# A change to a kernel

A Trainium2 kernel in Tile. Each change is traced through the code before it is run; then its result is given, and at the end why.

## The inputs

From the reference program:

~~~python
D_MODEL = 1024
BATCH = 1
SEQ = 256
DEPTH = 2
HEAD_DIM = 64
NSA_HEADS = 6
NSA_KV_GROUPS = 2
NSA_REP = NSA_HEADS // NSA_KV_GROUPS
N_BRANCH = 3
CMP_LEN = 32
CMP_STRIDE = 16
CMP_HIDDEN = 2 * HEAD_DIM
SEL_BLOCK = 64
SEL_TOP_N = 16
WINDOW = 512
NSA_Q_BLOCK = 32
MLA_HEADS = 5
MLA_Q_RANK = 256
MLA_KV_RANK = 128
MLA_NOPE_DIM = 64
MLA_ROPE_DIM = 32
MLA_V_DIM = 64
ATTN_Q_BLOCK = 128
RET_HEADS = 5
RET_CHUNK = 128
ROPE_THETA = 500000.0
PARTIAL_ROPE_DIM = HEAD_DIM // 4
RET_THETA = 10000.0
D_FF = 4 * D_MODEL
NORM_EPS = 1e-6
NEG_INF = -1e30
FORCE_SCORE = 1e9
NSA_Q_W = NSA_HEADS * HEAD_DIM
NSA_KV_W = NSA_KV_GROUPS * HEAD_DIM
NSA_GATE_W = NSA_HEADS * N_BRANCH
MLA_OUT_W = MLA_HEADS * MLA_V_DIM
RET_W = RET_HEADS * HEAD_DIM
MIX_WIDTH = NSA_Q_W + MLA_OUT_W + RET_W
IN_SIZES = (NSA_Q_W, NSA_KV_W, NSA_KV_W, NSA_KV_W, NSA_KV_W, NSA_KV_W, NSA_KV_W, NSA_GATE_W,
            MLA_Q_RANK, MLA_KV_RANK, MLA_ROPE_DIM, RET_W, RET_W, RET_W, RET_W)
CTX_LEN = 256
def setup_inputs(seed=0):
    out = dict(first_inputs(seed))
    for name, value in second_inputs(seed + 1).items():
        if name != "x":
            out[name + "_2"] = value
    return out
def setup_inputs(seed=0):
    import zlib
    import numpy as np
    out = dict(_drawn_inputs(seed))
    spreads = {}
    factors = {'ln1_gain': 2.784,
     'cmp_pos_k': 8.0,
     'mla_q_norm': 8.0,
     'mla_kv_norm': 8.0,
     'ret_gn_gain': 6.633,
     'final_gain': 2.807,
     'ctx_2': 3.464,
     'ab_b_ada_2': 8.0,
     'ab_norm_g_2': 8.0,
     'ab_conv_b_2': 8.0,
     'ab_ln_g_2': 8.0,
     'ab_ln_b_2': 8.0,
     'ab_q_norm_g_2': 8.0,
     'ab_k_norm_g_2': 8.0,
     'cd_b_ada_2': 8.0,
     'cd_norm_g_2': 7.008,
     'cd_rpb_2': 8.0}
    for name, (base, spread) in spreads.items():
        noise = np.random.default_rng([zlib.crc32(name.encode()), seed]).standard_normal(out[name].shape)
        drawn = base * np.exp(spread * noise) if base else spread * noise
        out[name] = __import__('jax').numpy.asarray(drawn.astype(out[name].dtype))
    for name, factor in factors.items():
        out[name] = (out[name] * factor).astype(out[name].dtype)
    return out
~~~

## The kernel

This version passes the check below. Parts that the changes do not touch are left out, as marked.

~~~python
import math
from contextlib import ExitStack
import numpy as np
import concourse.bass as bass
import concourse.tile as tile
from concourse import mybir
F32 = mybir.dt.float32
F32R = mybir.dt.float32r
BF = mybir.dt.bfloat16
I32 = mybir.dt.int32
AF = mybir.ActivationFunctionType
OP = mybir.AluOpType
AX = mybir.AxisListType
PSUM = bass.MemoryType.PSUM
P = 128
T = 256
D = 1024
# ... lines 18 to 23 stand in the diff
    return ap.bitcast(F32)
def constants():
# ... lines 26 to 35 left out
    dec = np.zeros((P, 5, T))
# ... lines 37 to 49 left out
    first = np.concatenate([c[k] for k in ("causal", "inv", "dec", "cmp_ok", "cmp_add", "sel")], 1)
# ... lines 51 to 74 left out
C2W = 576
# ... lines 76 to 109 stand in the diff
            if scale is None:
                nc.scalar.activation(out, in_, AF.Copy)
            else:
                nc.scalar.activation(out, in_, AF.Copy if isinstance(scale, float) else AF.Identity, scale=scale)
        elif scale is None:
            nc.vector.tensor_copy(out, in_)
        else:
            nc.vector.tensor_scalar(out, in_, scale, None, op0=OP.mult)
    def split(self, hi, lo, src, eng="act"):
# ... lines 119 to 123 left out
        nc.vector.tensor_tensor(lo, src, _f(hi), op=OP.subtract)
    def rsqrt(self, out, var, n, mul, pool):
        nc = self.nc
        bufs = 1 if n > 8 else 2
# ... lines 128 to 144 left out
    def bcast_row(self, pool, src, offset, n, name, tag=None, eng=None):
        t = pool.tile([P, n], F32, name=name, tag=tag or name)
        (eng or self.nc.sync).dma_start(t, dram_view(src, offset, [[0, P], [1, n]]))
# ... lines 148 to 163 stand in the diff
    def mm3(self, out, sh, sl, mh, ml, start, stop, **kw):
        nc = self.nc
# ... lines 166 to 172 stand in the diff
        for u, k0 in enumerate(order):
            wh, wl = self.unit(src, base + k0 * P * width + c0, P, per, n, P * width, width)
            for c in range(2):
                for j in range(per):
# ... lines 177 to 184 stand in the diff
        ps = [self.ps([P, 2, T], "ps_mm", "mm") for _ in range(2)]
        for u in range(KC // 2):
            wh, wl = self.unit(src, base + u * 2 * P * width + c0, P, 2, 512, P * width, width)
            for f in range(4):
                for j in range(2):
# ... lines 190 to 209 stand in the diff
            ps = self.ps([P, 4, P], "ps_at", "at")
# ... lines 211 to 214 left out
    def stats(self, src, r, pool):
        junk = pool.tile([P, D], BF, name="junk", tag="junk", bufs=1)
        ss = pool.tile([P, 1], F32, name="ss", tag="ss")
        self.nc.scalar.activation(junk, src, AF.Square, accum_out=ss)
        self.rsqrt(r, ss, 1, 1.0 / D, pool)
    def causal(self, S, stop=True):
        self.nc.tensor.matmul(S, self.identb, self.causalb, start=False, stop=stop)
    def probs(self, e, S, gate=None):
# ... lines 223 to 226 left out
        sums = pool.tile([P, 4], F32, name="ssum", tag="ssum", bufs=4)
        p = pool.tile([P, n, nb, P], F32, name="p", tag="p", bufs=e.pts)
        for i in range(n):
            nc.scalar.activation(p[:, i], S[:, i], AF.Exp, bias=m[:, i:i + 1], accum_out=sums[:, i:i + 1])
        nc.vector.reciprocal(sums[:, :n], sums[:, :n])
# ... lines 232 to 238 stand in the diff
        n = p.shape[1]
        pt = self.ps([P, n, P], "ps_pt", "at")
        for i in range(n):
            nc.tensor.transpose(pt[:, i], p[:, i], self.ident)
        pts = e.ap.tile([P, n, P], F32, name="pts", tag="pts", bufs=e.pts)
        self.evac(pts, pt)
        return pts
    def pair_pv(self, O, terms, first=True, last=True):
        nc = self.nc
        n = max(len(t) for t in terms)
        for b in range(n):
            for h, t in enumerate(terms):
# ... lines 251 to 256 stand in the diff
        for b in range(0, n, 4):
# ... lines 258 to 284 left out
        c1 = cp.tile([P, C1W], F32, name="c1")
        nc.scalar.dma_start(c1, a["const1"])
        k1 = lambda n: c1[:, C1[n][0]:C1[n][0] + C1[n][1]]
        self.dec = k1("dec").rearrange("p (h w) -> p h w", h=5)
# ... lines 289 to 319 left out
        rows = pool.tile([total, P], F32, name=name + "_rows")
        at = 0
        for src, off, n in srcs:
            nc.sync.dma_start(rows[at:at + n], dram_view(src, off, [[P, n], [1, P]]))
            at += n
        ps = self.ps([P, 512], "ps_at", "at")
# ... lines 326 to 331 left out
        self.mod, self.rows = {}, {}
        self.fm = fm = self.rows_to_fm(cp, pool, [
            (a["c_2"], 0, 8), (a["c_ctx_2"], 0, 8), (a["ab_b_ada_2"], 0, 24), (a["cd_b_ada_2"], 0, 24),
            (a["ab_norm_g_2"], 0, 8), (a["cd_norm_g_2"], 0, 8), (a["ab_conv_b_2"], 0, 4),
            (a["ab_ln_g_2"], 0, 4), (a["ab_ln_b_2"], 0, 4)], "fm")
        self.conv_b, self.ln_g, self.ln_b = fm[:, 80:84], fm[:, 84:88], fm[:, 88:92]
# ... lines 338 to 343 left out
    def ada(self, cp, name, boff, goff):
        nc, fm = self.nc, self.fm
        w = self.a[name + "_w_ada_2"]
        rows = self.rows[name] = cp.tile([P, 6, P], F32, name="ada_" + name)
        mod = cp.tile([P, 16, 2], F32, name="mod_" + name)
        gp = cp.tile([P, 8, 2], F32, name="gp_" + name)
# ... lines 350 to 356 stand in the diff
                        nc.tensor.matmul(ps[32 * j:32 * j + 32], self.sc[:, 2 * k2 + i], u[:, i, j * P:(j + 1) * P],
                                         start=i == 0, stop=i == 1)
                if k2 == 0:
                    nc.vector.tensor_copy(rows[:, t], ps)
                else:
                    nc.vector.tensor_tensor(rows[:, t], ps, rows[:, t], op=OP.add)
                yield
            if t < 4:
                ps = self.ps([P, 4, 32], "ps_at", "at")
                nc.tensor.transpose(ps.rearrange("p a b -> p (a b)"), rows[:, t], self.ident)
                nc.vector.tensor_tensor(mod[:, 4 * t:4 * t + 4], ps[:, :, 0:2],
                                        fm[:, boff + 4 * t:boff + 4 * t + 4][:, :, None].to_broadcast([P, 4, 2]), op=OP.add)
                yield
        nc.vector.tensor_scalar(gp, mod[:, 8:16], 1.0, None, op0=OP.add)
        nc.vector.tensor_tensor(gp, gp, fm[:, goff:goff + 8][:, :, None].to_broadcast([P, 8, 2]), op=OP.mult)
    def gate(self, pool, name, s):
        nc = self.nc
        g = self.bcast_row(pool, self.a[name + "_b_ada_2"], 2 * D, D, f"gate_{name}{s}", "gln")
        rows = self.rows[name]
        for t in range(2):
            ps = self.ps([P, 4, P], "ps_at", "at")
            for j in range(4):
                r = 32 * j + s
                nc.tensor.matmul(ps[:, j], self.ident[:, r:r + 1].to_broadcast([P, P]), rows[:, 4 + t], start=True, stop=True)
            gs = g[:, t * 512:(t + 1) * 512]
            nc.vector.tensor_tensor(gs, ps.rearrange("p a b -> p (a b)"), gs, op=OP.add)
        return g
    def first_layer(self, l, fillers):
# ... lines 385 to 387 left out
        fmp, sm = self.fmp, self.sm
        dq = nc.scalar if l == 0 else nc.sync
        with ExitStack() as cx:
            hm = cx.enter_context(tc.tile_pool(name="hm", bufs=1, reuse_waits="tile"))
# ... lines 392 to 397 stand in the diff
            mh = hm.tile([P, KC, T], F32R, name="mix_hi")
            ml = hm.tile([P, KC, T], F32R, name="mix_lo")
            r1 = sm.tile([P, 2, 2], F32, name="r1", tag="r1")
            for c in range(2):
                xg = fmp.tile([P, D], F32, name="xg")
# ... lines 403 to 406 left out
            for c in range(2):
                self.stats(self.x[:, c], r1[:, c, 0:1], sm)
            nc.vector.tensor_scalar(r1[:, :, 1], r1[:, :, 0], 0.125, None, op0=OP.mult)
# ... lines 410 to 416 stand in the diff
                self.tables(self.fmp, ap)
                self.conditions(self.cp, ap)
# ... lines 419 to 437 left out
            self.nsa_attend(e, qS, kS, vc, gV, sig, mh, ml)
# ... lines 439 to 446 stand in the diff
            hh = ap.tile([P, KC, T], F32R, name="h2_hi", bufs=1)
            hl = ap.tile([P, KC, T], F32R, name="h2_lo", bufs=1)
            r2 = sm.tile([P, 2], F32, name="r2", tag="r2")
            for c in range(2):
                xg = fmp.tile([P, D], F32, name="xg")
# ... lines 452 to 457 left out
            for c in range(2):
                self.stats(self.x[:, c], r2[:, c:c + 1], sm)
# ... lines 460 to 465 stand in the diff
            for g in range(NG + 1):
                cur = None
                if g < NG:
                    uh = ap.tile([P, 4, T], F32R, name="uh")
                    ul = ap.tile([P, 4, T], F32R, name="ul")
                    def up(b, ps, uh=uh, ul=ul):
# ... lines 472 to 474 left out
                        nc.scalar.activation(uh[:, 2 * b:2 * b + 2], t, AF.Square)
# ... lines 476 to 494 stand in the diff
        ch = ap.tile([P, 3, T], F32R, name="ch", tag="ch", bufs=1)
# ... lines 496 to 523 left out
        for h0, nh in ((0, 3), (3, 2)):
            self.proj_tm(a["mla_w_ukv"], l * 128 * 640, 640, h0 * 128, nh * 128, ch[:, 2:3], cl[:, 2:3],
                         kv(h0, nh), kcs=1)
        qT = ap.tile([96, 5, T], F32, name="mqT", tag="qT", bufs=1)
        kT = ap.tile([96, 5, T], F32, name="mkT", tag="kT", bufs=1)
# ... lines 529 to 543 left out
        qT, kT, v = latent
        for c in range(2):
            O = self.ps([P, 3, P], "ps_o", e.o)
# ... lines 547 to 550 left out
                S = self.ps([P, n, c + 1, P], "ps_s", e.s)
# ... lines 552 to 597 left out
        ap, sm = e.ap, e.sm
# ... lines 599 to 633 left out
        nc.scalar.activation(ht, ht, AF.Tanh, scale=math.sqrt(2.0 / math.pi))
# ... lines 635 to 638 left out
        ps = self.ps([P, 2, 16], "ps_at", "at")
# ... lines 640 to 644 left out
        ps = self.ps([16, 2, 64], "ps_at", "at")
# ... lines 646 to 652 left out
        ap, sm = e.ap, e.sm
        for c in range(2):
            cs = slice(c * P, (c + 1) * P)
            O = self.ps([P, 3, P], "ps_o", e.o)
# ... lines 657 to 663 left out
                        S = self.ps([P, 2, 144], "ps_s", e.s)
# ... lines 665 to 677 left out
                        S = self.ps([P, 272], "ps_s", e.s)
# ... lines 679 to 709 left out
    def retention(self, e, gr, ggn, mh, ml):
        nc = self.nc
        ap, sm = e.ap, e.sm
        gq, gk, gv, gg = gr
        qT = ap.tile([P, 3, T], F32, name="rqT", tag="qT", bufs=1)
        kT = ap.tile([P, 3, T], F32, name="rkT", tag="kT", bufs=1)
        for c in range(2):
            cos, sin = self.cos[:, c, 24:], self.sin[:, c, 24:]
            for src, dst in ((gq, qT), (gk, kT)):
                self.rope_half(src[:, c].rearrange("p (h d) -> p h d", h=5), 5, 32, cos, sin, ap)
                ps = self.ps([P, 3, P], "ps_at", "at")
                for j in range(3):
                    w = min(128, 320 - 128 * j)
# ... lines 723 to 752 stand in the diff
            self.rsqrt(mean, var, 5, 1.0 / 64, sm)
# ... lines 754 to 761 left out
                nc.tensor.transpose(ps[:, j], out[:, j * P:(j + 1) * P], self.ident)
# ... lines 763 to 779 stand in the diff
        gp, mod = self.mod[name]
        for c in range(2):
            r = sm.tile([P, 1], F32, name="rm2", tag="rm2")
            self.stats(src[:, c], r, sm)
            xr = e.rows.tile([P, D], F32, name="xr", tag="xg", bufs=1)
            nc.vector.tensor_scalar(xr, src[:, c], r, None, op0=OP.mult)
            for h in range(2):
                ps = self.ps([P, 4, P], "ps_at", "at")
# ... lines 788 to 794 stand in the diff
                        nc.vector.tensor_scalar(full[:, j], ps[:, j], gp[:, k, s:s + 1], mod[:, k, s:s + 1],
                                                op0=OP.mult, op1=OP.add)
                    else:
                        nc.scalar.activation(full[:, j], ps[:, j], AF.Identity, bias=mod[:, k, s:s + 1],
# ... lines 799 to 804 stand in the diff
        nc.scalar.activation(th, ps, AF.Tanh, scale=0.5)
        nc.vector.scalar_tensor_tensor(out, th, 1.0, ps, op0=OP.add, op1=OP.mult)
# ... lines 807 to 826 stand in the diff
        nc.vector.tensor_tensor(pair(out)[:, :, :, 0], pair(x)[:, :, :, 0], pair(s_)[:, :, :, 1], op=OP.subtract)
        nc.vector.tensor_tensor(pair(out)[:, :, :, 1], pair(x)[:, :, :, 1], pair(s_)[:, :, :, 0], op=OP.add)
    def ab_consts(self, pool, cp, kv):
        nc, a = self.nc, self.a
        wrow = pool.tile([31, 512], F32, name="wrow", tag="xg", bufs=1)
        nc.sync.dma_start(wrow, a["ab_conv_w_2"][0])
        ps = self.ps([P, 4, 31], "ps_at", "at")
        for b in range(4):
            nc.tensor.transpose(ps[:, b], wrow[:, b * P:(b + 1) * P], self.ident[:31, :31])
        self.taps = cp.tile([P, 4, 31], F32, name="taps")
        self.evac(self.taps, ps, "dve", 0.5)
        self.ones = cp.tile([P, P], F32, name="ones")
        nc.vector.memset(self.ones, 1.0 / 512)
        self.gq = self.bcast_row(cp, a["ab_q_norm_g_2"], 0, 64, "gq")
        self.gk = self.bcast_row(cp, a["ab_k_norm_g_2"], 0, 64, "gk")
        nc.vector.tensor_scalar(self.gq, self.gq, 0.125, None, op0=OP.mult)
        self.kS_ab = kv.tile([P, 2, 2, 512], F32R, name="kS_ab")
        self.v_ab = kv.tile([P, 4, P], F32, name="v_ab")
    def ab_front(self, e, s, src, keep):
        nc, a = self.nc, self.a
# ... lines 847 to 860 stand in the diff
        def glu(b, ps):
            th = ap.tile([P, 2, T], F32, name="z_th", tag="z_th")
            nc.scalar.activation(th, ps, AF.Tanh, scale=0.5)
            nc.vector.scalar_tensor_tensor(up[:, 2 * b:2 * b + 2, 15:15 + T], th, 1.0, av[:, 2 * b:2 * b + 2],
# ... lines 865 to 870 stand in the diff
        def kv(c, ps):
# ... lines 872 to 878 stand in the diff
                                  lambda b, w: self.kS_ab[:, :, :, at:at + P].rearrange("p g a t -> p (g a) t"))
# ... lines 880 to 899 stand in the diff
            for j in range(4):
# ... lines 901 to 903 left out
                    S = self.ps([P, 2, 2, P], "ps_s", e.s)
# ... lines 905 to 908 left out
                else:
                    for t in range(2):
                        S = self.ps([P, 1, 4, P], "ps_s", e.s)
                        self.ab_scores(S.rearrange("p n b k -> p (n b k)"), qS[:, 2 * j + t, c * P:(c + 1) * P], g, nk * P)
                        pt = self.probs(e, S)
                        terms.append([(v[:, b, 64 * g:64 * g + 64], pt[:, b]) for b in range(4)])
# ... lines 915 to 923 stand in the diff
        nc.vector.tensor_tensor(cv, cv, ps[:, None, :].to_broadcast([P, 4, T]), op=OP.subtract)
        sq = ap.tile([P, 4, T], F32, name="ln_sq", tag="qS_ab", bufs=1)
        nc.scalar.activation(sq, cv, AF.Square)
        ps = self.ps([P, T], "ps_at", "at")
# ... lines 928 to 934 left out
        nc.scalar.activation(sq, cv, AF.Tanh, scale=0.5)
        nc.vector.scalar_tensor_tensor(cv, sq, 1.0, cv, op0=OP.add, op1=OP.mult)
        self.front[s] = (cv, yT)
        yield
    def ab_scores(self, S, q, g, n):
        for i in range(2):
            self.nc.tensor.matmul(S, q, self.kS_ab[:, g, i, :n], start=i == 0, stop=i == 1)
    def ab_back(self, e, s, src, keep):
# ... lines 943 to 967 stand in the diff
        t = e.ap.tile([P, 512], F32, name="res_t", tag="res_t", bufs=1)
        nc.vector.tensor_tensor(t, ps, gate[:, s], op=OP.mult)
        nc.vector.tensor_tensor(dst[:, c, s], dst[:, c, s], t, op=OP.add)
    def fourier_consts(self, e):
        nc, a = self.nc, self.a
        fmp, ap = e.fm, e.ap
# ... lines 974 to 983 left out
        dft = e.rows.tile([P, 1024], F32, name="dft", tag="xg", bufs=1)
        nc.sync.dma_start(dft, a["const3"])
# ... lines 986 to 1021 stand in the diff
            bias.append(t)
# ... lines 1023 to 1029 left out
                    S = self.ps([P, 1, 4, P], "ps_s", e.s)
# ... lines 1031 to 1036 left out
                O = self.ps([P, P], "ps_o", e.o)
# ... lines 1038 to 1043 left out
        zs = ap.tile([P, 8, T], F32, name="zs", bufs=1)
# ... lines 1045 to 1047 left out
        yh = fmp.tile([P, KC, T], F32R, name="fm_hi")
        yl = fmp.tile([P, KC, T], F32R, name="fm_lo")
# ... lines 1050 to 1065 left out
        gate = self.gate(e.rows, "cd", 0)
# ... lines 1067 to 1069 left out
    def run(self):
        tc, nc, a = self.tc, self.nc, self.a
        def pool(ctx, name, bufs, **kw):
            return ctx.enter_context(tc.tile_pool(name=name, bufs=bufs, reuse_waits="tile", **kw))
        with ExitStack() as ctx, ExitStack() as side, ExitStack() as side2:
            cp = self.cp = pool(ctx, "const", 1)
            self.wpool = pool(ctx, "weights", 1)
            self.psum = pool(ctx, "psum", 2, space=PSUM)
# ... lines 1078 to 1103 stand in the diff
                ax = [k2(n).rearrange("p (c d) -> p c d", c=2) for n in ("ax_cos", "ax_sin")]
                self.win, self.dft_gc, self.dft_gs = k2("win"), k2("dft_gc"), k2("dft_gs")
                self.rope = {}
                for name, g in (("q", self.gq), ("k", self.gk)):
                    for c in range(2):
                        t = p2.tile([P, 2, 64], F32, name=f"rope_{name}{c}")
                        for i in range(2):
# ... lines 1111 to 1132 stand in the diff
          "ab_w_in_2", "ab_conv_w_2", "ab_conv_b_2", "ab_ln_g_2", "ab_ln_b_2", "ab_q_norm_g_2", "ab_k_norm_g_2",
# ... lines 1134 to 1141 left out
    rows = np.asarray(inputs["cd_rpb_2"])[0][:, dr[:, None, :, None], dc[None, :, None, :]]
# ... lines 1143 to 1162 left out
~~~

## The check

Each version is built for the chip and then run in the instruction-level simulator with its race detector on. The run must end, and the outputs must be finite and agree with the reference within bounds. A version can fail by a data race, a semaphore race, a deadlock, NaN or inf, wrong values, a read of memory that it has not written, or a refusal by the build. The simulator fills memory that was never written with NaN and refuses most reads of bytes that still belong to an earlier tile. Tile gives a tile its slot at its first write; tiles of one tag take their slots in the order in which the code first writes them, while other ready work may be reordered; a deadlock over slots is found when the kernel is built. The race detector takes semaphore waits and drains, with what follows from them, as order. Queue order serves between TensorE's matmuls and transposes, except in the row-tile case below; on another engine it does not order a compute instruction's write after an earlier compute instruction's read, whatever the distance. It also counts as data races, when nothing orders them, two engines on one PSUM bank and 32-partition quadrant, reads included; two matmuls from different row tiles of one tiling mode into one bank and quadrant; and two Pool instructions in which different Q7 cores both read or both write the same 16 partitions, the cores being counted from each operand's start partition. A wait on an engine's compute instruction covers its earlier compute instructions. Most reads of SBUF or PSUM bytes last written under another tensor's name are refused, padding included.

## Change 1, to the kernel above

~~~diff
--- before.py
+++ after.py
@@ -18,6 +18,7 @@
 KC = D // P
 EPS = 1e-6
 NEG = -1e30
+PROJ = "projection"
 TWO_PI = (6.28125, 1.93500518798828125e-3, 3.01991598195675285e-7)
 PI_SAFE = 3.1415925
 def _f(ap):
@@ -76,34 +77,40 @@
 def dram_view(ap, offset, dims):
     return bass.AP(tensor=ap.tensor, offset=ap.offset + offset, ap=[list(d) for d in dims])
 class Env:
-    def __init__(self, ap, fm, sm, s="acc", o="acc", rows=None, pts=2):
-        self.ap, self.fm, self.sm, self.s, self.o, self.rows, self.pts = ap, fm, sm, s, o, rows or fm, pts
+    def __init__(self, ap, fm, sm, s="s", o="o", rows=None, pts=2, scale="dve"):
+        self.ap, self.fm, self.sm, self.s, self.o, self.rows_, self.pts, self.scale = ap, fm, sm, s, o, rows or fm, pts, scale
+    @property
+    def rows(self):
+        return self.rows_() if callable(self.rows_) else self.rows_
 class Kernel:
     def __init__(self, tc, a, out, dbg=None):
         self.tc, self.nc, self.a, self.out = tc, tc.nc, a, out
         self.dbg = dbg or {}
-        self.filler, self.rate, self.credit = None, 0.0, 0.0
+        self.filler, self.filling = None, False
         self.front, self.front_h = {}, {}
     def fill(self, gen, rate):
-        self.filler, self.rate, self.credit = gen, rate, 0.0
-    def tick(self):
-        if self.filler is None:
+        self.filler, self.rate, self.credit, self.next = gen, rate, 0.0, None
+    def tick(self, closed=False):
+        if self.filler is None or self.filling:
             return
-        self.credit += self.rate
-        while self.credit >= 1.0 and self.filler is not None:
+        self.credit = min(self.credit + self.rate, 8.0)
+        while self.credit >= 1.0 and self.filler is not None and (closed or self.next != PROJ):
             self.credit -= 1.0
-            if next(self.filler, self) is self:
-                self.filler = None
+            self.step()
+    def step(self):
+        self.filling = True
+        self.next = next(self.filler, self)
+        self.filling = False
+        if self.next is self:
+            self.filler = None
     def finish(self):
-        if self.filler is not None:
-            for _ in self.filler:
-                pass
-        self.filler = None
+        while self.filler is not None:
+            self.step()
     def dump(self, name, ap):
         if name in self.dbg:
             self.nc.sync.dma_start(self.dbg[name], ap)
     def ps(self, shape, name, tag):
-        return self.psum.tile(shape, F32, name=name, tag=tag, bufs=4 if tag == "acc" else 2)
+        return self.psum.tile(shape, F32, name=name, tag=tag, bufs={"s": 3, "o": 1}.get(tag, 2))
     def evac(self, out, in_, eng="act", scale=None):
         nc = self.nc
         if eng == "act":
@@ -148,16 +155,16 @@
         return t
     def unit(self, src, offset, rows, a, n, stride_a, stride_p):
         nc = self.nc
-        raw = self.wpool.tile([P, 1024], F32, name="w_raw", tag="w_raw", bufs=3)
-        hi = self.wpool.tile([P, 1024], F32R, name="w_hi", tag="w_hi", bufs=4)
-        lo = self.wpool.tile([P, 1024], F32R, name="w_lo", tag="w_lo", bufs=4)
+        raw = self.wpool.tile([P, 1024], F32, name="w_raw", tag="w_raw", bufs=4)
+        hi = self.wpool.tile([P, 1024], F32R, name="w_hi", tag="w_hi", bufs=3)
+        lo = self.wpool.tile([P, 1024], F32R, name="w_lo", tag="w_lo", bufs=3)
         v = raw[:rows, :a * n].rearrange("p (a n) -> p a n", a=a)
         nc.sync.dma_start(v, dram_view(src, offset, [[stride_p, rows], [stride_a, a], [1, n]]))
         self.split(hi[:rows, :a * n], lo[:rows, :a * n], raw[:rows, :a * n])
         return (hi[:, :a * n].rearrange("p (a n) -> p a n", a=a),
                 lo[:, :a * n].rearrange("p (a n) -> p a n", a=a))
-    def raw_unit(self, src, offset, rows, a, n, stride_a, stride_p, tag="w_raw", bufs=3):
-        raw = self.wpool.tile([P, 1024], F32, name=tag, tag=tag, bufs=bufs)
+    def raw_unit(self, src, offset, rows, a, n, stride_a, stride_p, tag="w_raw", bufs=4, pool=None):
+        raw = (pool or self.wpool).tile([P, 1024], F32, name=tag, tag=tag, bufs=bufs)
         v = raw[:rows, :a * n].rearrange("p (a n) -> p a n", a=a)
         self.nc.sync.dma_start(v, dram_view(src, offset, [[stride_p, rows], [stride_a, a], [1, n]]))
         return v
@@ -166,7 +173,7 @@
         nc.tensor.matmul(out, sh, mh, start=start, stop=False, **kw)
         nc.tensor.matmul(out, sh, ml, start=False, stop=False, **kw)
         nc.tensor.matmul(out, sl, mh, start=False, stop=stop, **kw)
-    def proj_tm(self, src, base, width, c0, n, hh, hl, evac, kcs=KC, order=None, ticks=False):
+    def proj_tm(self, src, base, width, c0, n, hh, hl, evac, kcs=KC, order=None):
         ps = [self.ps([P, 512], "ps_mm", "mm") for _ in range(2)]
         per = 2 if kcs % 2 == 0 else 1
         order = order or range(0, kcs, per)
@@ -177,8 +184,7 @@
                     k = k0 + j
                     self.mm3(ps[c][:, :n], hh[:, k, c * P:(c + 1) * P], hl[:, k, c * P:(c + 1) * P],
                              wh[:, j], wl[:, j], u == 0 and j == 0, u == len(order) - 1 and j == per - 1)
-            if ticks:
-                self.tick()
+            self.tick()
         for c in range(2):
             evac(c, ps[c][:, :n])
     def proj_fm(self, src, base, width, c0, hh, hl, evac):
@@ -190,20 +196,25 @@
                     k = 2 * u + j
                     self.mm3(ps[f // 2][:, f % 2], wh[:, j, f * P:(f + 1) * P], wl[:, j, f * P:(f + 1) * P],
                              hh[:, k], hl[:, k], k == 0 and f % 2 == 0, k == KC - 1, skip_group_check=True)
+            self.tick()
         for b in range(2):
             evac(b, ps[b])
-    def proj_out(self, src, base, kcs, sh, sl, acc, first, last, ticks=False):
-        for j, k in enumerate(kcs):
-            wh, wl = self.unit(src, base + k * P * D, P, 1, D, 0, D)
+    def proj_out(self, src, base, kcs, sh, sl, acc, first, last):
+        n = len(kcs)
+        j = 0
+        while j < n:
+            m = 2 if last and j == n - 2 else 1
+            ws = [self.unit(src, base + k * P * D, P, 1, D, 0, D) for k in kcs[j:j + m]]
             for c in range(2):
-                for h in range(2):
-                    self.mm3(acc[c][h], sh[:, j, c * P:(c + 1) * P], sl[:, j, c * P:(c + 1) * P],
-                             wh[:, 0, h * 512:(h + 1) * 512], wl[:, 0, h * 512:(h + 1) * 512],
-                             first and j == 0, last and j == len(kcs) - 1)
-            if ticks:
-                self.tick()
+                for i, (wh, wl) in enumerate(ws):
+                    for h in range(2):
+                        self.mm3(acc[c][h], sh[:, j + i, c * P:(c + 1) * P], sl[:, j + i, c * P:(c + 1) * P],
+                                 wh[:, 0, h * 512:(h + 1) * 512], wl[:, 0, h * 512:(h + 1) * 512],
+                                 first and j == 0, last and j + i == n - 1)
+            j += m
+            self.tick()
     def accs(self):
-        return [[self.ps([P, 512], "ps_acc", "acc") for _ in range(2)] for _ in range(2)]
+        return [[self.ps([P, 512], "ps_acc", t) for t in row] for row in (("s", "s"), ("s", "o"))]
     def to_fm(self, src, hh, hl, c, halves=(0, 1)):
         nc = self.nc
         for h in halves:
@@ -232,7 +243,7 @@
         if gate is not None:
             nc.vector.tensor_tensor(sums[:, :n], sums[:, :n], gate, op=OP.mult)
         for i in range(n):
-            nc.vector.tensor_scalar(p[:, i], p[:, i], sums[:, i:i + 1], None, op0=OP.mult)
+            self.evac(p[:, i], p[:, i], e.scale, sums[:, i:i + 1])
         return self.transposed(e, p.rearrange("p n b k -> p (n b) k"))
     def transposed(self, e, p):
         nc = self.nc
@@ -251,6 +262,7 @@
                 if b < len(t):
                     nc.tensor.matmul(O[64 * h:64 * h + 64], t[b][0], t[b][1], start=first and b == 0,
                                      stop=last and b == len(t) - 1, skip_group_check=True)
+        self.tick()
     def stack_transposed(self, e, st, outs):
         nc = self.nc
         n = st.shape[1]
@@ -350,7 +362,7 @@
         self.mod[name] = (gp, mod)
         for t in range(6):
             for k2 in range(4):
-                u = self.raw_unit(w, k2 * 2 * P * 3 * D + t * 512, P, 2, 512, P * 3 * D, 3 * D, "a_raw", 2)
+                u = self.raw_unit(w, k2 * 2 * P * 3 * D + t * 512, P, 2, 512, P * 3 * D, 3 * D, "a_raw", 2, self.apool)
                 ps = self.ps([P, P], "ps_at", "at")
                 for i in range(2):
                     for j in range(4):
@@ -392,6 +404,7 @@
             g4 = cx.enter_context(tc.tile_pool(name="g4", bufs=1, reuse_waits="tile"))
             ap = cx.enter_context(tc.tile_pool(name="act1", bufs=2, reuse_waits="tile"))
             e = Env(ap, fmp, sm, pts=4)
+            self.apool = hm
             gln1 = self.bcast_row(fmp, a["ln1_gain"], l * D, D, "gln", eng=dq)
             hh = hm.tile([P, KC, T], F32R, name="fm_hi")
             hl = hm.tile([P, KC, T], F32R, name="fm_lo")
@@ -410,7 +423,7 @@
             def group(c0, n, name, tag=None, scaled=0):
                 t = (g4 if tag is None else ap).tile([P, 2, n], F32, name=name, tag=tag or name, bufs=1)
                 self.proj_tm(W, wb, NIN, c0, n, hh, hl,
-                             lambda c, ps: self.evac(t[:, c], ps, "act", r1[:, c, scaled:scaled + 1]), ticks=True)
+                             lambda c, ps: self.evac(t[:, c], ps, "act", r1[:, c, scaled:scaled + 1]))
                 return t
             gA = group(1152, 434, "gA")
             if l == 0:
@@ -439,8 +452,7 @@
             for h in range(2):
                 self.proj_tm(a["w_out"], l * D * D, D, 512 * h, 512, mh, ml,
                              lambda c, ps, h=h: nc.vector.tensor_tensor(
-                                 self.x[:, c, 512 * h:512 * h + 512], ps, self.x[:, c, 512 * h:512 * h + 512], op=OP.add),
-                             order=(4, 6, 2, 0), ticks=True)
+                                 self.x[:, c, 512 * h:512 * h + 512], ps, self.x[:, c, 512 * h:512 * h + 512], op=OP.add), order=(4, 6, 2, 0))
             self.finish()
         with ExitStack() as cx:
             ap = cx.enter_context(tc.tile_pool(name="ffn", bufs=2, reuse_waits="tile"))
@@ -460,6 +472,8 @@
                 nc.vector.tensor_tensor(r2[:, c:c + 1], r2[:, c:c + 1], r2[:, c:c + 1], op=OP.mult)
             if fillers[1] is not None:
                 self.fill(*fillers[1])
+            if l == 1:
+                gfin = self.bcast_row(fmp, a["final_gain"], 0, D, "gln")
             acc = self.accs()
             prev = None
             NG = 8
@@ -476,19 +490,20 @@
                         nc.vector.tensor_tensor(u, t, t, op=OP.mult)
                         nc.vector.tensor_tensor(ul[:, 2 * b:2 * b + 2], u, _f(uh[:, 2 * b:2 * b + 2]), op=OP.subtract)
                     self.proj_fm(a["w_up"], l * D * 4096, 4096, g * 512, hh, hl, up)
-                    self.tick()
+                    self.tick(True)
                     cur = (uh, ul)
                 if prev is not None:
                     self.proj_out(a["w_down"], l * 4096 * D + (g - 1) * 512 * D, range(4), prev[0], prev[1],
                                   acc, g == 1, g == NG)
-                    self.tick()
+                    self.tick(True)
                 prev = cur
             for c in range(2):
                 for h in range(2):
                     s = slice(h * 512, (h + 1) * 512)
                     nc.vector.scalar_tensor_tensor(self.x[:, c, s], acc[c][h], r2[:, c:c + 1], self.x[:, c, s],
                                                    op0=OP.mult, op1=OP.add)
-            self.finish()
+                if l == 1:
+                    self.final_norm(gfin, self.x, c, sm)
     def mla_prepare(self, l, e, gA, gmla):
         nc, a = self.nc, self.a
         ap, sm = e.ap, e.sm
@@ -723,30 +738,29 @@
                     nc.tensor.transpose(ps[:w, j], src[:, c, j * 128:j * 128 + w], self.ident)
                 self.evac(dst[:, :2, c * P:(c + 1) * P], ps[:, :2])
                 self.evac(dst[:64, 2, c * P:(c + 1) * P], ps[:64, 2])
-        O = [self.ps([P, 5, 64], "ps_o", "acc") for _ in range(2)]
-        for h in range(5):
-            j, par = divmod(h, 2)
-            pr = slice(64 * par, 64 * par + 64)
-            S = self.ps([P, 384], "ps_s", "acc")
-            nc.tensor.matmul(S[:, :T], kT[pr, j, :P], qT[pr, j, :], start=True, stop=True)
-            nc.tensor.matmul(S[:, T:], kT[pr, j, P:], qT[pr, j, P:], start=True, stop=True)
-            pt = ap.tile([P, 384], F32, name="rpt", tag="rpt")
-            nc.vector.tensor_tensor(pt[:, :T], S[:, :T], self.dec[:, h], op=OP.mult)
-            nc.vector.tensor_tensor(pt[:, T:], S[:, T:], self.dec[:, h, :P], op=OP.mult)
-            v = lambda c: gv[:, c, h * 64:h * 64 + 64]
-            nc.tensor.matmul(O[0][:, h], pt[:, :P], v(0), start=True, stop=True)
-            nc.tensor.matmul(O[1][:, h], pt[:, P:T], v(0), start=True, stop=False)
-            nc.tensor.matmul(O[1][:, h], pt[:, T:], v(1), start=False, stop=True)
-        rout = ap.tile([P, 2, 384], F32, name="rout", tag="kT", bufs=1)
-        for c in range(2):
+        rout = ap.tile([P, 2, 384], F32, name="rout", tag="rout", bufs=1)
+        for c in range(2):
+            O = self.ps([P, 5, 64], "ps_o", e.o)
+            for h in range(5):
+                j, par = divmod(h, 2)
+                pr = slice(64 * par, 64 * par + 64)
+                S = self.ps([P, c + 1, P], "ps_s", e.s)
+                pt = ap.tile([P, 2, P], F32, name="rpt", tag="p", bufs=e.pts)
+                for b in range(c + 1):
+                    nc.tensor.matmul(S[:, b], kT[pr, j, b * P:(b + 1) * P], qT[pr, j, c * P:(c + 1) * P], start=True, stop=True)
+                    d = (c - b) * P
+                    nc.vector.tensor_tensor(pt[:, b], S[:, b], self.dec[:, h, d:d + P], op=OP.mult)
+                for b in range(c + 1):
+                    nc.tensor.matmul(O[:, h], pt[:, b], gv[:, b, h * 64:h * 64 + 64], start=b == 0, stop=b == c)
             mean = sm.tile([P, 5], F32, name="gmean", tag="gmean")
             var = sm.tile([P, 5], F32, name="gvar", tag="gvar")
             out = rout[:, c]
             nc.vector.memset(out[:, :64], 0.0)
             o = out[:, 64:].rearrange("p (h d) -> p h d", h=5)
-            nc.vector.tensor_reduce(mean, O[c], axis=AX.X, op=OP.add)
+            self.evac(o, O)
+            nc.vector.tensor_reduce(mean, o, axis=AX.X, op=OP.add)
             nc.vector.tensor_scalar(mean, mean, 1.0 / 64, None, op0=OP.mult)
-            nc.vector.tensor_tensor(o, O[c], mean[:, :, None].to_broadcast([P, 5, 64]), op=OP.subtract)
+            nc.vector.tensor_tensor(o, o, mean[:, :, None].to_broadcast([P, 5, 64]), op=OP.subtract)
             sq = ap.tile([P, 5, 64], F32, name="gsq", tag="rope_c", bufs=1)
             nc.scalar.activation(sq, o, AF.Square)
             nc.vector.tensor_reduce(var, sq, axis=AX.X, op=OP.add)
@@ -763,17 +777,15 @@
             cs = slice(c * P, (c + 1) * P)
             self.split(mh[:, 6:8, cs], ml[:, 6:8, cs], ps[:, 1:])
             self.split(mh[64:, 5, cs], ml[64:, 5, cs], ps[64:, 0])
-    def final_norm(self, gain, dst, sm, fmp, store=None):
-        nc = self.nc
-        g = self.bcast_row(fmp, gain, 0, D, "gln")
-        for c in range(2):
-            r = sm.tile([P, 1], F32, name="rf", tag="rf")
-            self.stats(self.x[:, c], r, sm)
-            for h in range(2):
-                s = slice(h * 512, (h + 1) * 512)
-                nc.vector.scalar_tensor_tensor(dst[:, c, s], self.x[:, c, s], r, g[:, s], op0=OP.mult, op1=OP.mult)
-                if store is not None:
-                    nc.sync.dma_start(store[0, c * P:(c + 1) * P, s], dst[:, c, s])
+    def final_norm(self, g, dst, c, sm, store=None):
+        nc = self.nc
+        r = sm.tile([P, 1], F32, name="rf", tag="rf")
+        self.stats(self.x[:, c], r, sm)
+        for h in range(2):
+            s = slice(h * 512, (h + 1) * 512)
+            nc.vector.scalar_tensor_tensor(dst[:, c, s], self.x[:, c, s], r, g[:, s], op0=OP.mult, op1=OP.mult)
+            if store is not None:
+                nc.sync.dma_start(store[0, c * P:(c + 1) * P, s], dst[:, c, s])
     def modulated(self, e, src, name, s, hh, hl):
         nc = self.nc
         ap, sm = e.ap, e.sm
@@ -788,7 +800,7 @@
                 for j in range(4):
                     k = 4 * h + j
                     nc.tensor.transpose(ps[:, j], xr[:, k * P:(k + 1) * P], self.ident)
-                full = ap.tile([P, 4, P], F32, name="h_full", tag="p")
+                full = ap.tile([P, 4, P], F32, name="h_full", tag="p", bufs=e.pts)
                 for j in range(4):
                     k = 4 * h + j
                     if j % 2:
@@ -799,6 +811,7 @@
                                              scale=gp[:, k, s:s + 1])
                 cs = slice(c * P, (c + 1) * P)
                 self.split(hh[:, 4 * h:4 * h + 4, cs], hl[:, 4 * h:4 * h + 4, cs], full)
+                yield
     def silu2(self, e, out, ps):
         nc = self.nc
         th = e.ap.tile([P, 2, T], F32, name="z_th", tag="z_th")
@@ -807,20 +820,20 @@
     def head_norm(self, e, ps, nh, g, cos_sin, out):
         nc = self.nc
         ap, sm = e.ap, e.sm
-        x = ap.tile([P, nh, 64], F32, name="hn_x", tag="pts")
-        sq = ap.tile([P, nh, 64], F32, name="hn_q", tag="p")
-        psv = ps.rearrange("p (h d) -> p h d", h=nh)
-        nc.scalar.activation(sq, psv, AF.Square)
+        x = ap.tile([P, nh, 64], F32, name="hn_x", tag="pts", bufs=e.pts)
+        sq = ap.tile([P, nh, 64], F32, name="hn_q", tag="p", bufs=e.pts)
+        self.evac(x.rearrange("p h d -> p (h d)"), ps)
+        nc.scalar.activation(sq, x, AF.Square)
         ss = sm.tile([P, nh], F32, name="hn_s", tag=f"hn_s{nh}")
         nc.vector.tensor_reduce(ss, sq, axis=AX.X, op=OP.add)
         r = sm.tile([P, nh], F32, name="hn_r", tag=f"hn_r{nh}")
         self.rsqrt(r, ss, nh, 1.0 / 64, sm)
-        nc.vector.tensor_tensor(x, psv, r[:, :, None].to_broadcast([P, nh, 64]), op=OP.mult)
+        nc.vector.tensor_tensor(x, x, r[:, :, None].to_broadcast([P, nh, 64]), op=OP.mult)
         if cos_sin is None:
             nc.vector.tensor_tensor(out, x, g[:, None, :].to_broadcast([P, nh, 64]), op=OP.mult)
             return
         gc, gs = cos_sin
-        s_ = ap.tile([P, nh, 64], F32, name="hn_q", tag="p")
+        s_ = ap.tile([P, nh, 64], F32, name="hn_q", tag="p", bufs=e.pts)
         nc.vector.tensor_tensor(s_, x, gs[:, None, :].to_broadcast([P, nh, 64]), op=OP.mult)
         nc.vector.tensor_tensor(x, x, gc[:, None, :].to_broadcast([P, nh, 64]), op=OP.mult)
         pair = lambda t: t.rearrange("p h (d e) -> p h d e", e=2)
@@ -847,14 +860,14 @@
         ap, sm = e.ap, e.sm
         W, NIN = a["ab_w_in_2"], 2816
         v = self.v_ab
-        hh = keep.tile([P, KC, T], F32R, name="fm_hi")
-        hl = keep.tile([P, KC, T], F32R, name="fm_lo")
+        hh = e.fm.tile([P, KC, T], F32R, name="fm_hi")
+        hl = e.fm.tile([P, KC, T], F32R, name="fm_lo")
         self.front_h[s] = (hh, hl)
-        self.modulated(e, src, "ab", s, hh, hl)
-        yield
+        yield from self.modulated(e, src, "ab", s, hh, hl)
+        yield PROJ
         av = keep.tile([P, 4, T], F32, name="a_val", tag="yT", bufs=1)
         self.proj_fm(W, 0, NIN, 0, hh, hl, lambda b, ps: self.evac(av[:, 2 * b:2 * b + 2], ps))
-        yield
+        yield PROJ
         up = ap.tile([P, 4, T + 30], F32, name="u_pad", bufs=1)
         nc.vector.memset(up[:, :, :15], 0.0)
         nc.vector.memset(up[:, :, 15 + T:], 0.0)
@@ -865,6 +878,22 @@
                                            op0=OP.add, op1=OP.mult)
         self.proj_fm(W, 0, NIN, 512, hh, hl, glu)
         yield
+        cv = keep.tile([P, 4, T], F32, name="conv", tag="conv", bufs=1)
+        def convolution():
+            for k0 in range(0, 31, 8):
+                for b in range(4):
+                    for k in range(k0, min(k0 + 8, 31)):
+                        if k == 0:
+                            nc.vector.tensor_scalar(cv[:, b], up[:, b, 0:T], self.taps[:, b, 0:1], self.conv_b[:, b:b + 1],
+                                                    op0=OP.mult, op1=OP.add)
+                        else:
+                            nc.vector.scalar_tensor_tensor(cv[:, b], up[:, b, k:k + T], self.taps[:, b, k:k + 1], cv[:, b],
+                                                           op0=OP.mult, op1=OP.add)
+                    yield
+        pieces = convolution()
+        for _ in range(2):
+            next(pieces)
+            yield PROJ if _ else None
         qS = ap.tile([P, 8, T], F32R, name="qS_ab", tag="qS_ab", bufs=1)
         rope = lambda g, c: None if s else self.rope[g, c]
         t0 = 0 if s else 2
@@ -872,7 +901,7 @@
             self.evac(v[:, t0 + c], ps[:, 128:])
             kn = ap.tile([P, 2, 64], F32, name="kn", tag="kn")
             self.head_norm(e, ps[:, :128], 2, self.gk, rope("k", c), kn)
-            st = ap.tile([P, 2, 2, 2, 64], F32R, name="kst", tag="p")
+            st = ap.tile([P, 2, 2, 2, 64], F32R, name="kst", tag="p", bufs=e.pts)
             self.split(st[:, :, 0], st[:, :, 1], kn[:, :, None, :].to_broadcast([P, 2, 2, 64]))
             at = (t0 + c) * P
             self.stack_transposed(e, st.rearrange("p g a t d -> p (g a) (t d)"),
@@ -880,20 +909,18 @@
         def qs(c, ps):
             qn = ap.tile([P, 8, 64], F32, name="qn", tag="z_th")
             self.head_norm(e, ps, 8, self.gq, rope("q", c), qn)
-            st = keep.tile([P, 8, 2, 64], F32R, name="qst", tag="conv", bufs=1)
+            st = ap.tile([P, 8, 2, 64], F32R, name="qst", tag="qst", bufs=1)
             self.split(st[:, :, 0], st[:, :, 1], qn)
             self.stack_transposed(e, st.rearrange("p h a d -> p h (a d)"),
                                   lambda b, w: qS[:, b:b + w, c * P:(c + 1) * P])
         self.proj_tm(W, 0, NIN, 1536, 256, hh, hl, kv)
+        yield
+        next(pieces)
+        yield PROJ
         self.proj_tm(W, 0, NIN, 1024, 512, hh, hl, qs)
         yield
-        cv = keep.tile([P, 4, T], F32, name="conv", tag="conv", bufs=1)
-        def conv(b):
-            nc.vector.tensor_scalar(cv[:, b], up[:, b, 0:T], self.taps[:, b, 0:1], self.conv_b[:, b:b + 1],
-                                    op0=OP.mult, op1=OP.add)
-            for k in range(1, 31):
-                nc.vector.scalar_tensor_tensor(cv[:, b], up[:, b, k:k + T], self.taps[:, b, k:k + 1], cv[:, b],
-                                               op0=OP.mult, op1=OP.add)
+        next(pieces)
+        yield
         nk = 2 if s else 4
         yT = keep.tile([P, 4, T], F32, name="yT", tag="yT", bufs=1)
         for c in range(2):
@@ -915,9 +942,12 @@
                 O = self.ps([P, P], "ps_o", e.o)
                 self.pair_pv(O, terms)
                 self.evac(yT[:, j, c * P:(c + 1) * P], O)
-                if j % 2:
-                    conv(2 * c + j // 2)
                 yield
+                for _ in range(2 if c == 0 else 1):
+                    next(pieces)
+                    yield
+        for _ in pieces:
+            yield
         ps = self.ps([P, T], "ps_at", "at")
         for b in range(4):
             nc.tensor.matmul(ps, self.ones, cv[:, b], start=b == 0, stop=b == 3)
@@ -943,25 +973,26 @@
         nc, a = self.nc, self.a
         W, NIN = a["ab_w_in_2"], 2816
         zs = keep.tile([P, 8, T], F32, name="zs", bufs=1)
-        gate = None
+        hh, hl = self.front_h[s]
         for h in range(2):
-            hh, hl = self.front_h[s]
+            yield PROJ
             self.proj_fm(W, 0, NIN, 1792 + 512 * h, hh, hl,
                          lambda b, ps, h=h: self.silu2(e, zs[:, 4 * h + 2 * b:4 * h + 2 * b + 2], ps))
-            yield
+        yield
         cv, yT = self.front[s]
-        yh = keep.tile([P, KC, T], F32R, name="fm_hi")
-        yl = keep.tile([P, KC, T], F32R, name="fm_lo")
+        yh = e.fm.tile([P, KC, T], F32R, name="fm_hi")
+        yl = e.fm.tile([P, KC, T], F32R, name="fm_lo")
         for part, y, f in ((slice(4, 8), yT, 0.5), (slice(0, 4), cv, 0.25)):
             nc.vector.scalar_tensor_tensor(zs[:, part], y, f, zs[:, part], op0=OP.mult, op1=OP.mult)
             self.split(yh[:, part], yl[:, part], zs[:, part])
+            yield
         gate = self.gate(e.rows, "ab", s)
-        yield
         for h in range(2):
+            yield PROJ
             self.proj_tm(a["ab_w_out_2"], 0, D, 512 * h, 512, yh, yl,
                          lambda c, ps, h=h: self.residual(e, src, ps, gate, c, h), order=(4, 6, 0, 2))
-            yield
         self.dump("ab_ctx" if s else "ab_x", src)
+        yield
     def residual(self, e, dst, ps, gate, c, h):
         nc = self.nc
         s = slice(h * 512, (h + 1) * 512)
@@ -986,36 +1017,28 @@
         self.split(dh, dl, dft.rearrange("p (i k) -> p i k", i=2))
         view = lambda t: t.rearrange("p i (c k) -> p i c k", c=2)
         return mh, ml, view(dh), view(dl)
-    def cd_keys(self, e, s, src, hh, hl):
+    def cd_keys(self, s, hh, hl):
         W, NIN = self.a["cd_w_in_2"], 3072
         t0 = 2 if s else 0
         kT, v = self.kT_cd, self.v_cd
-        self.modulated(e, src, "cd", s, hh, hl)
-        yield
         self.proj_fm(W, 0, NIN, 1024, hh, hl, lambda b, ps: self.evac(kT[:, 2 * b:2 * b + 2, t0 * P:(t0 + 2) * P], ps))
-        yield
         self.proj_tm(W, 0, NIN, 1536, 512, hh, hl, lambda c, ps: self.evac(v[:, t0 + c], ps))
-        yield
-    def layer_cd(self, e, xc):
+    def layer_cd(self, e, kh, kl):
         nc, a = self.nc, self.a
         ap, sm, fmp = e.ap, e.sm, e.fm
         W, NIN = a["cd_w_in_2"], 3072
         kT, v = self.kT_cd, self.v_cd
         hh = fmp.tile([P, KC, T], F32R, name="fm_hi")
         hl = fmp.tile([P, KC, T], F32R, name="fm_lo")
-        kh = fmp.tile([P, KC, T], F32R, name="kfm_hi", tag="rpb0")
-        kl = fmp.tile([P, KC, T], F32R, name="kfm_lo", tag="rpb1")
-        main, ctx = self.cd_keys(e, 0, self.x, hh, hl), self.cd_keys(e, 1, xc, kh, kl)
-        next(main)
-        for _ in ctx:
+        for _ in self.modulated(e, self.x, "cd", 0, hh, hl):
             pass
+        self.cd_keys(1, kh, kl)
         qT = ap.tile([P, 4, T], F32, name="qT_cd", bufs=1)
         self.proj_fm(W, 0, NIN, 512, hh, hl, lambda b, ps: self.evac(qT[:, 2 * b:2 * b + 2], ps, "act", 0.125))
-        for _ in main:
-            pass
+        self.cd_keys(0, hh, hl)
         bias = []
         for c in range(2):
-            t = fmp.tile([P, 8, T], F32, name=f"rpb{c}")
+            t = self.ctx_in.tile([P, 8, T], F32, name=f"rpb{c}", tag=("fm_hi", "fm_lo")[c])
             nc.sync.dma_start(t, a["rpb_rows"][c])
             tv = t.rearrange("p h (r w) -> p (h r) w", w=64)
             nc.vector.tensor_tensor(tv, tv, self.win[:, None, :].to_broadcast([P, 32, 64]), op=OP.add)
@@ -1078,26 +1101,30 @@
             self.setup(cp)
             def context():
                 self.ctx_in = pool(side, "ctx_in", 1, side="right")
-                self.ctx_keep = pool(side2, "ctx_keep", 1, side="right")
-                xc = self.xc = self.ctx_in.tile([P, 2, D], F32, name="xc")
+                keep = pool(side2, "ctx_keep", 1, side="right")
+                xc = self.ctx_in.tile([P, 2, D], F32, name="xc")
                 with ExitStack() as cx:
-                    e = Env(pool(cx, "ctx_act", 2, side="right"), None, self.sm, s="at", o="at", rows=self.fmp)
+                    e = Env(pool(cx, "ctx_act", 2, side="right"), self.ctx_in, self.sm, s="at", o="at", rows=lambda: self.fmp)
                     for c in range(2):
                         nc.sync.dma_start(xc[:, c], a["ctx_2"][0, c * P:(c + 1) * P, :])
-                    self.ab_consts(e.rows, cp, self.ctx_keep)
+                    self.ab_consts(self.fmp, cp, keep)
                     yield
-                    yield from self.ab_front(e, 1, xc, self.ctx_keep)
+                    yield from self.ab_front(e, 1, xc, keep)
+                e = Env(keep, self.ctx_in, self.sm, rows=lambda: self.fmp)
+                yield from self.ab_back(e, 1, xc, keep)
+                self.kh = self.ctx_in.tile([P, KC, T], F32R, name="fm_hi")
+                self.kl = self.ctx_in.tile([P, KC, T], F32R, name="fm_lo")
+                yield from self.modulated(e, xc, "cd", 1, self.kh, self.kl)
+            self.sm = pool(ctx, "small", 2)
             with ExitStack() as c1:
                 self.fmp = pool(c1, "fm1", 1)
-                self.sm = pool(c1, "small1", 2)
-                self.first_layer(0, [(self.ada(cp, "ab", 16, 64), 0.9), None])
+                self.first_layer(0, [(self.ada(cp, "ab", 16, 64), 0.5), None])
                 self.dump("x0", self.x)
-                self.first_layer(1, [(self.ada(cp, "cd", 40, 72), 0.9), (context(), 0.8)])
+                self.first_layer(1, [(self.ada(cp, "cd", 40, 72), 0.5), (context(), 0.7)])
                 self.dump("x1", self.x)
-                self.final_norm(a["final_gain"], self.x, self.sm, self.fmp)
+            sm = self.sm
             with ExitStack() as c2:
                 p2 = pool(c2, "second", 1)
-                sm = pool(c2, "small2", 2)
                 k2t = p2.tile([P, C2W], F32, name="c2")
                 nc.sync.dma_start(k2t, a["const2"])
                 k2 = lambda n: k2t[:, C2[n][0]:C2[n][0] + C2[n][1]]
@@ -1111,22 +1138,24 @@
                             nc.vector.tensor_tensor(t[:, i], ax[i][:, c], g, op=OP.mult)
                         self.rope[name, c] = (t[:, 0], t[:, 1])
                 with ExitStack() as c3:
-                    fm = pool(c3, "fm2", 1)
-                    e = Env(pool(c3, "act2", 2), fm, sm)
-                    self.fill(self.ab_back(e, 1, self.xc, self.ctx_keep), 0.4)
+                    self.fmp = fm = pool(c3, "fm2", 1)
+                    e = Env(pool(c3, "act2", 2), fm, sm, pts=3, scale="act")
+                    self.rate = 0.5
                     for _ in self.ab_front(e, 0, self.x, fm):
-                        self.tick()
+                        self.tick(True)
+                    for _ in self.ab_back(e, 0, self.x, fm):
+                        self.tick(True)
                     self.finish()
-                    for _ in self.ab_back(e, 0, self.x, fm):
-                        pass
                 side2.close()
                 with ExitStack() as c3:
                     p3 = pool(c3, "cdkv", 1)
                     self.kT_cd = p3.tile([P, 4, 512], F32, name="kT_cd")
                     self.v_cd = p3.tile([P, 4, 512], F32, name="v_cd")
-                    e = Env(pool(c3, "act3", 2), pool(c3, "fm3", 1), sm)
-                    self.layer_cd(e, self.xc)
-                    self.final_norm(a["final_norm_g_2"], self.x, sm, e.fm, self.out)
+                    e = Env(pool(c3, "act3", 2), pool(c3, "fm3", 1), sm, pts=3)
+                    self.layer_cd(e, self.kh, self.kl)
+                    g = self.bcast_row(e.fm, a["final_norm_g_2"], 0, D, "gln")
+                    for c in range(2):
+                        self.final_norm(g, self.x, c, sm, self.out)
 INPUTS = ["x", "positions", "ln1_gain", "w_in", "cmp_pos_k", "cmp_w1_k", "cmp_w2_k", "cmp_pos_v", "cmp_w1_v",
           "cmp_w2_v", "mla_q_norm", "mla_w_uq", "mla_kv_norm", "mla_w_ukv", "ret_gn_gain", "w_out", "ln2_gain",
           "w_up", "w_down", "final_gain", "c_2", "ctx_2", "c_ctx_2", "ab_w_ada_2", "ab_b_ada_2", "ab_norm_g_2",
~~~

### Trace

1. Hunks in order.
- `PROJ` marker string.
- `Env` gets default tags "s"/"o", a callable `rows`, and `scale`.
- `tick`/`step`/`finish` are rewritten.
- `ps` gives bufs s 3, o 1, others 2.
- Weight slots: raw 4, hi 3, lo 3; `raw_unit` takes a pool.
- `proj_tm`, `proj_fm`, `proj_out` and `pair_pv` always tick; `proj_out` pairs its last two units.
- `accs` uses tags s, s, s, o.
- `probs` scales through `evac`; ada weights go to `apool` = `hm`.
- FFN: `gfin` is loaded, the ticks are closed, `finish` is gone, and `final_norm` runs per c.
- `retention` is recast per c; `rout` gets its own tag.
- `modulated` is a generator; `head_norm` evacuates first.
- `ab_front` has a piecewise convolution and tag "qst"; `ab_back` yields PROJ.
- cd: context modulation moves into `context`; rpb goes to `ctx_in` tags fm_hi/fm_lo.
- `run`: one `small` pool, `rows=lambda: self.fmp`, context carried past layer 1.

2. PSUM total: mm 2, at 2, s 3, o 1 make 8 banks. `accs` makes three s tiles and one o tile, all held from their first write, in the first `proj_out`, to the end of the FFN. Does a filler in the FFN need s or o? The context's front has `s="at", o="at"`. Its back uses only `proj_fm`, `proj_tm` (mm) and `gate` (at). No s/o is asked for.

3. Can a filler open mm tiles while the main projection holds both? `while ... and (closed or self.next != PROJ)` bars it at open ticks, provided each projection step is announced. In `ab_front`: `yield PROJ` stands before av; the next before glu; `yield PROJ if _ else None` gives None, then PROJ before kv; `next(pieces); yield PROJ` before qs. In `ab_back` each projection follows `yield PROJ`. Ticks inside a filler's own projection stop at `self.filling`. The question closes.

4. Does `next(pieces)` run dry? There are 4 k0 values times 4 b, so 16 yields. Uses: 2, then 1, then 1, then 4 × 2 for c = 0, then 4 × 1 for c = 1, total 16. The closing `for _ in pieces` takes the end. k ranges 0–7, 8–15, 16–23, 24–30 cover 31 taps. No StopIteration.

5. `retention`. For c = 0: S[:, 0] = k block 0 against q block 0, times dec[0:128]. For c = 1: b = 0 uses d = 128 and b = 1 uses d = 0. The removed code used dec[:, h] over 256 columns for block 0 and `:P` for block 1, so the factors agree. O[:, h] opens with b == 0 and nothing else starts in that bank before b == c ends the group; finished heads keep data, since the Trainium skill's PSUM page says a first matmul clears the bits and not the data. `rout` leaves tag "kT" because kT is still read at c = 1. Sound.

6. `proj_out`, last call, n = 4: j = 0, m = 1; j = 1, m = 1; j = 2, m = 2. Stop falls at j + i == 3. Two units are live, under 3 hi/lo slots. Three ticks in that call, four in the others.

7. `final_norm` in the FFN: `gfin = self.bcast_row(fmp, a["final_gain"], 0, D, "gln")`. `tag=tag or name` makes the tag "gln" in `fmp`, pool "fm1", `pool(c1, "fm1", 1)`, hence one slot. The ln2 gain, if it holds that tag, is an earlier tile. `gfin` is first written before any FFN projection and last read in `self.final_norm(gfin, self.x, c, sm)` for c = 1, after all accumulation.

8. Does anything else take "gln" of fm1 between? `gate` does: `self.bcast_row(pool, self.a[name + "_b_ada_2"], 2 * D, D, f"gate_{name}{s}", "gln")`. The context's back calls `self.gate(e.rows, "ab", s)` with `rows=lambda: self.fmp`; while layer 1 runs, `self.fmp` is fm1. So the clash is real if that step is met inside the FFN.

9. Which step is it? Counting yields in the printed context: ab_consts 1; modulated four, 2–5; PROJ 6; av 7; glu 8; pieces 9, 10; kv 11; PROJ 12; qs 13; piece 14. Attention at c = 0 gives 4 × 3, reaching 26; c = 1 gives 4 × 2, reaching 34. The closing `yield` is 35. `ab_back`: PROJ 36, PROJ 37, plain 38, parts 39 and 40. Step 41 runs `gate`, ending at PROJ; 42 runs the first output projection. Lines inside `ab_front` are left out; no yield in them is printed.

10. How many ticks? g = 0: 4 in `proj_fm` plus one closed, 5. g = 1..7: 5 plus 4 in `proj_out` plus one closed, 10 each. g = 8: 3 + 1. Total 79, with closed ticks at 5, 10, ..., 75 and 79. At rate 0.7 the total credit is 55.3. A PROJ block lasts under five ticks, so at most about 3.5 credits pile up and the cap of 8 loses nothing.
- Tick 55 (closed): 38.5 credits, step 38 done.
- Tick 59 (open): 41.3, step 41 emits `gate`; next is PROJ.
- Tick 60 (closed, in g = 6 after `proj_fm`): 42 credits, step 42 emits `proj_tm` of `ab_w_out_2` with `residual`.
About thirteen hidden yields would be needed to push step 42 past the last `proj_fm`.

11. What waits on what? The gate tile's first write is its DMA, which needs the only "gln" slot, still `gfin`'s. `gfin` is released only after `final_norm`. The gate's adds (`op=OP.add` into gs) wait for that DMA, holding both "at" banks. Step 42 first-writes both mm tiles; they are freed only by `nc.vector.tensor_tensor(t, ps, gate[:, s], op=OP.mult)`, which needs the gate. The main `proj_fm` for g = 7 takes mm tiles after those in tag order, so it cannot start; without it `acc` never completes, x is never updated and `final_norm` never reads `gfin`. The cycle is closed: gln → final_norm → acc → mm → residual → gate → gln. Reordering other ready work does not break it, because each link is a slot or a data dependence.

12. Remaining places. `apool` is `hm`, and `finish` precedes its end. rpb in `ctx_in` follows kh/kl, whose last read is `cd_keys(1)`, emitted earlier. Right-side pools close act, keep, in: last in, first out. `self.fmp` is reset to fm2 before the next tick. `head_norm`'s x is written by `evac` before its reads. Space: weights shrink from 52 to 40 KiB while the right side gains; the total cannot be formed.

13. Weighing: the only fault found is the slot cycle on "gln" in fm1. It is independent of timing, since ticks are counted at trace time, and the build's scheduling would meet it before any simulation. The remaining doubt is unseen yields in the front. Forecast: deadlock over slots, found when the kernel is built.

Verdict before the run: it deadlocks (chance of passing: 8 in 100).

### Result

The version deadlocked.

~~~text
DeadlockException: Deadlock detected!
Tile gate_ab1_9340 (needed by I-9341, InstDMACopy from kernel.py::154) is waiting for a slot of tag 'gln' of pool 'fm1' (bufs=1); all of that tag's slots are held by gln_6713.
Tile ps_mm_9518 (needed by I-9526, InstMatmult from kernel.py::173) is waiting for a slot of tag 'mm' of pool 'psum' (bufs=2); all of that tag's slots are held by ps_mm_9438, ps_mm_9439.
Tile w_hi_9575 (needed by I-9578, InstActivation from kernel.py::128) is waiting for a slot of tag 'w_hi' (without tag= or offset=, a tile's tag is its name) of pool 'weights' (bufs=3); all of that tag's slots are held by w_hi_9521, w_hi_9539, w_hi_9557.
Tile w_raw_9780 (needed by I-9783, InstDMACopy from kernel.py::162) is waiting for a slot of tag 'w_raw' (without tag= or offset=, a tile's tag is its name) of pool 'weights' (bufs=4); all of that tag's slots are held by w_raw_9574, w_raw_9647, w_raw_9708, w_raw_9738.
If the tiles on a line above must be live at the same time, raise bufs= for their tag or give some of them another tag.
  line 1189, in kernel: nc = build(arrays)
  line 1183, in build: with tile.TileContext(nc) as tc:
~~~

## Trying a fix

Step 11 found this cycle: `gate_ab1_9340` lacks the `gln` slot of `fm1` held by `gln_6713`, which is `gfin`; `ps_mm_9438` and `ps_mm_9439` await the gate and block `ps_mm_9518`. The load of `gfin` must follow the loop, after the context gate's last read, which costs no space.

~~~diff
--- before.py
+++ after.py
@@ -473,6 +473,4 @@
             if fillers[1] is not None:
                 self.fill(*fillers[1])
-            if l == 1:
-                gfin = self.bcast_row(fmp, a["final_gain"], 0, D, "gln")
             acc = self.accs()
             prev = None
@@ -498,4 +496,6 @@
                     self.tick(True)
                 prev = cur
+            if l == 1:
+                gfin = self.bcast_row(fmp, a["final_gain"], 0, D, "gln")
             for c in range(2):
                 for h in range(2):
~~~

By the printed count, `gate` comes at step 41 and its last residual at step 43, while 79 ticks at 0.7 allow 55 steps, so no gate is open when `gfin` takes the slot. Twelve spare steps cover a few unseen yields. The patch adds no bytes. Left over is what the deadlock may have hidden: a fault in the cd tiles placed in `ctx_in`. Passing is more likely than not. Chance of passing: 69 in 100.

The patched version passed the check.

The run confirms that the deadlock is gone and that neither the second phase's space nor the cd tiles in `ctx_in` hid a fault; the patched version was not run on a chip. The patch cures the fault and keeps the change. It gives up only the early load of `gfin`. Another place to mend is the pool that the context's `gate` call takes its tile from.

## Why change 1 failed

The deciding rule comes from the code and the message: with `bufs=1`, a second tile of a tag gets the slot only after the first tile's last reader. A load placed before a long phase and read at its end therefore holds back, until that last read, every filler step that asks for that tag of that pool; it deadlocks where the last read in turn waits on such a step.

Before the change, `final_norm` loaded its gain after the FFN, and the context filler held only `ab_consts` and `ab_front`; `ab_back` ran later with a second-stage pool.

On a chip. The build stops while the instructions are being ordered, so no program exists and nothing reaches a chip.

The trace in hindsight. Steps 7 to 9 and step 11 decided it, and by the true cause.

Step 10 is false in "Tick 60 … step 42 emits `proj_tm`". Between the end of `gate` and the first output projection there are 84 ids: likely 12 for `up` and 72 for the four `proj_out` units of g = 6. So the emission likely came at closed tick 65, after `proj_out`. Sixty additions of 0.7 probably left the credit just under 1. Tick 59 for the gate fits the ids. Step 10's "A PROJ block lasts under five ticks" and its "at most about 3.5 credits" then fail too: the block from tick 59 to tick 65 lasts six ticks and lets about 4.5 credits pile up, still under the cap of 8.

Step 10 is also false in "About thirteen hidden yields". Four would make the projection step 46, which 45.5 credits at tick 65 do not reach, and its PROJ would then hold it until closed tick 70, after the last `proj_fm`.

By the id spacing, the first mm waiter is the filler's second output projection; g = 7, which step 11 names, queues behind it.

Step 9 rested on left-out lines of `ab_front`; the deadlock and the id spacing fit its count. No second fault was named, and the patched version showed none. The doubt about reaching the gate in time is settled.

To carry over. When a tile's load moves ahead of a long phase and its last read to the end, list every filler step traced within that phase and check whether any asks for the same pool and tag while later work of the phase waits on that step.
